# Three-stage block: mixed branches, state-space with forgetting attention, product-key experts

A Trainium2 kernel in Tile, and a series of changes to it. Each change is traced through the code, then its result is given.

The main loop streams weight chunks from HBM into three `wr` slots. ScalarE and VectorE, or GpSimd in VectorE's place where `catch` is given `G`, split each half chunk into a float32r high part `h` and low part `l`, and TensorE multiplies these with split activations into the `pm` banks. Side work such as convolution, gating, attention, top-k and gate building is written as Python generators on four lanes; `bg` steps them between the matmuls of each half chunk, and flags and `tasks.done` order them against the main stream. Each lane has one PSUM bank, `bg{lane}`, and scratch in pools that are opened and closed per block. Tile orders accesses to one tile in the order in which the code traces them, so what counts is the order in which the generators and the main stream reach each line.

## The inputs

The reference program's inputs, by name, type and shape:

~~~text
x: float32 [1, 256, 2048]
w_in: float32 [1, 2048, 18688]
pool_w: float32 [1, 4, 256, 256]
pool_scale: float32 [1, 1024]
sgu_ln_g: float32 [1, 1024]
sgu_ln_b: float32 [1, 1024]
sgu_w: float32 [1, 8, 128, 128]
sgu_b: float32 [1, 8, 128]
attn_sinks: float32 [1, 16]
rel_bias: float32 [32, 16]
conv_w: float32 [1, 31, 1024]
conv_b: float32 [1, 1024]
conv_ln_g: float32 [1, 1024]
conv_ln_b: float32 [1, 1024]
w_branch: float32 [1, 4, 1024, 2048]
w_out: float32 [1, 2048, 2048]
ln_g: float32 [1, 2048]
ln_b: float32 [1, 2048]
ln1_w_2: float32 [2048]
w_in_2: float32 [2048, 5664]
conv_w_2: float32 [4, 1536]
conv_b_2: float32 [1536]
dt_bias_2: float32 [16]
a_log_2: float32 [16]
d_skip_2: float32 [16]
ssd_norm_w_2: float32 [1024]
fox_f_bias_2: float32 [16]
w_out_2: float32 [2048, 2048]
ln2_w_2: float32 [2048]
peer_wq_2: float32 [2048, 2048]
peer_k1_2: float32 [8, 128, 128]
peer_k2_2: float32 [8, 128, 128]
peer_u_2: float32 [16384, 2048]
peer_v_2: float32 [16384, 2048]
lnf_w_2: float32 [2048]
~~~

## The kernel

This version passes the check below. Parts that the changes do not touch are left out, as marked.

~~~python
from contextlib import ExitStack
import concourse.bass as bass
import concourse.tile as tile
from concourse import mybir
F32 = mybir.dt.float32
FR = mybir.dt.float32r
U32 = mybir.dt.uint32
AF = mybir.ActivationFunctionType
OP = mybir.AluOpType
AX = mybir.AxisListType
PSUM = bass.MemoryType.PSUM
DRAM = bass.MemoryType.DRAM
P = 128
D = 2048
KT = 16
S = 256
ALPHA = 2.0 ** 0.25
NEG = -1e30
RAW_BUFS = 3
SPLIT_BUFS = 4
HALF = 1024
CONV_K = 31
POOL_GROUPS = 4
C_ID, C_TRI, C_ONE, C_IOTA, C_MASK, C_CORR, C_AVG = range(7)
PAR = {}
# ... lines 26 to 30 left out
N_PAR = _n
ROW = {}
_n = 0
for _name, _w in (("sgu_g", 1024), ("sgu_lb", 1024), ("sgu_b", 1024), ("ln_g", 2048), ("ln_b", 2048),
                  ("lnf", 2048), ("sinks", 16), ("dtf_bias", 32),
                  ("a_log", 16), ("d_skip", 16)):
    ROW[_name] = (_n, _w)
    _n += _w
N_ROW = _n
GO, WAIT, BLOCKED = 0, 1, 2
HORIZON = 5.0
SLACK = -0.5
RATE3 = 2.25
class Ctx:
    def __init__(self):
        self.t, self.eng = 0.0, None
class Tasks:
    def __init__(self, n):
        self.lanes = [None] * n
        self.queue = []
        self.done = set()
        self.clock = {"pe": 0.0, "dve": 0.0, "act": 0.0}
        self.main = Ctx()
        self.cur = self.main
        self.table = None
        self.now = 0
        self.budget = {"pe": 0.0, "dve": 0.0, "act": 0.0}
        self.rate = None
    def add(self, name, make):
        self.queue.append((name, make))
    def fill(self):
        for i, t in enumerate(self.lanes):
            if t is None and self.queue:
                name, make = self.queue.pop(0)
                self.lanes[i] = (name, make(i), Ctx())
# ... lines 66 to 76 left out
    def room(self):
        if self.rate:
            return self.budget["dve"] < 0 and self.budget["act"] < 0
        c = self.clock
        return max(c["dve"], c["act"]) < c["pe"] + HORIZON
    def tick(self):
# ... lines 83 to 86 left out
        for i in range(len(self.lanes)):
            first = True
            while self.lanes[i] is not None and self.room():
# ... lines 90 to 92 left out
                if self.step(i) != GO:
                    break
    def require(self, *names):
        n = 0
        need = [x for x in names if x not in self.done]
        while need:
            self.fill()
            live = [i for i, t in enumerate(self.lanes) if t is not None and t[0] in need]
            if not live:
                live = [i for i, t in enumerate(self.lanes) if t is not None]
            for i in live:
                self.step(i)
            need = [x for x in need if x not in self.done]
            n += 1
            assert n < 100000, need
    def charge(self, eng, cost):
        c = self.cur
        lag = 0.0 if c.eng is None else 0.25 if c.eng != eng else 0.125 if eng == "dve" else 0.0
        t = max(self.clock[eng], c.t + lag) + cost
        self.clock[eng] = t
        if c is not self.main:
            c.t, c.eng = t, eng
def size(ap):
    n = 1
    for d in ap.shape[1:]:
        n *= d
    return n
TABLES = {AF.Sigmoid: "sigmoid", AF.Exp: "exp", AF.Sqrt: "sqrt", AF.Gelu: "gelu"}
class Meter:
    def __init__(self, eng, tasks, which):
        self.eng, self.tasks, self.which = eng, tasks, which
# ... lines 124 to 153 left out
        def call(out, *a, **k):
            self.tasks.charge(self.which, self.cost(name, out, a, k))
            if self.tasks.rate:
                self.tasks.budget[self.which] += self.plain(name, out, a)
            return f(out, *a, **k)
        return call
def kern(tc, A, out):
    nc = tc.nc
    with ExitStack() as ctx:
        ctx.enter_context(tc.manual_schedule())
        _kern(tc, nc, ctx, A, out)
def _kern(tc, nc, ctx, A, out):
    tasks = Tasks(4)
    V, SC, G, PE = Meter(nc.vector, tasks, "dve"), Meter(nc.scalar, tasks, "act"), nc.gpsimd, Meter(nc.tensor, tasks, "pe")
    per = ctx.enter_context(tc.tile_pool(name="per", bufs=1))
    wraw = ctx.enter_context(tc.tile_pool(name="wraw", bufs=RAW_BUFS))
    wspl = ctx.enter_context(tc.tile_pool(name="wspl", bufs=SPLIT_BUFS))
    pm = ctx.enter_context(tc.tile_pool(name="pm", bufs=4, space=PSUM))
    pab = ctx.enter_context(tc.tile_pool(name="pab", bufs=1, space=PSUM))
    dram = ctx.enter_context(tc.tile_pool(name="dram", bufs=1, space=DRAM))
    XH = per.tile([P, KT, S], FR, name="XH")
    XL = per.tile([P, KT, S], FR, name="XL")
    X = [per.tile([P, D], F32, name=f"X{t}") for t in range(2)]
    cst = per.tile([P, 7, P], F32, name="cst")
    par = per.tile([P, N_PAR], F32, name="par")
    eps5 = per.tile([P, 1], F32, name="eps5")
    eps6 = per.tile([P, 1], F32, name="eps6")
    small = per.tile([P, 64], F32, name="small")
    Gd = dram.tile([P, 4, P, 64], F32, name="Gd")
    Ad = dram.tile([P, P, S], F32, name="Ad")
# ... lines 184 to 189 left out
    def pv(name, i=0, n=1):
        o, _ = PAR[name]
        return par[:, o + i:o + i + n]
    def row_ap(name):
        o, w = ROW[name]
        src = A["rows"]
        return bass.AP(tensor=src.tensor, offset=src.offset + o, ap=[[0, P], [1, w]])
    flags = {}
    state = {}
    def pA(lane):
        return pab.tile([P, 512], F32, name=f"bg{lane}")
    stream = []
    LOOK = SPLIT_BUFS - 1
    def add_chunks(src, idxs, fns, cols=D, pres=None):
        for n, i in enumerate(idxs):
            stream.append((src[i], cols, fns[n], pres[n] if pres else None))
    raws, splits = {}, {}
    def load(c):
        if c >= len(stream):
            return
        src, cols, _, _ = stream[c]
        t = wraw.tile([P, D], F32, name="wr")
        nc.sync.dma_start(t[:, :cols], src)
        raws[c] = t
    def split(hc, eng=None):
        c, half = divmod(hc, 2)
        if c >= len(stream):
            return
        n = stream[c][1] // 2
        r = raws[c][:, half * n:half * n + n]
        h = wspl.tile([P, HALF], FR, name="wh")
        l = wspl.tile([P, HALF], FR, name="wl")
        SC.copy(h[:, :n], r)
        (eng or V).tensor_sub(l[:, :n], r, h[:, :n].bitcast(F32))
        splits[hc] = (h, l, max(tasks.clock["dve"], tasks.clock["act"]))
        if half:
            load(c + RAW_BUFS)
    later = []
    def bg():
        now, later[:] = list(later), []
        for f in now:
            f()
        tasks.tick()
    def T_chunk(evac):
        def fn(half, hi, lo):
            h = hi.rearrange("p (k n) -> p k n", k=8)
            l = lo.rearrange("p (k n) -> p k n", k=8)
            if half == 0:
                state["tp"] = pm.tile([P, 512], F32, name="pm")
# ... lines 239 to 249 left out
    def N_chunk(kq, evac, korder=(0, 1, 2, 3), hold=False, lead=None):
        def fn(half, hi, lo):
            h = hi.rearrange("p (k n) -> p k n", k=2)
            l = lo.rearrange("p (k n) -> p k n", k=2)
            if kq == 0 and half == 0:
                state["np"] = [pm.tile([P, 512], F32, name="pm") for _ in range(2)]
# ... lines 256 to 279 left out
                    def ev():
                        for t in range(2):
                            evac(t, ps[t])
# ... lines 283 to 294 left out
    def catch(upto, eng=None):
        while state["next"] <= upto:
            split(state["next"], eng)
            state["next"] += 1
    pend = []
    def flush():
        while pend:
            pend.pop(0)()
    p1 = ExitStack()
    a1 = p1.enter_context(tc.tile_pool(name="a1", bufs=1))
    w1 = p1.enter_context(tc.tile_pool(name="w1", bufs=2))
    B4 = [a1.tile([P, 1024], F32, name=f"B4{i}") for i in range(4)]
    YH = a1.tile([P, 8, S], FR, name="YH")
    YL = a1.tile([P, 8, S], FR, name="YL")
    R = a1.tile([P, 8 * 286 + 8 * 272], F32, name="R")
    AP_ = R[:, :8 * 272].rearrange("p (j t) -> p j t", j=8)
    GLU = R[:, 8 * 272:].rearrange("p (j t) -> p j t", j=8)
    M = R[:, :KT * S].rearrange("p (j t) -> p j t", j=KT)
    CV = a1.tile([P, 8, S], F32, name="CV")
    GC = a1.tile([P, 8, S], F32, name="GC")
    VQ = a1.tile([P, D], F32, name="VQ")
    SV = VQ.rearrange("p (t c) -> p t c", t=2)
    Q = VQ.rearrange("p (j t) -> p j t", j=8)
    U_ = X[0].rearrange("p (j t) -> p j t", j=8)
    GA = X[1].rearrange("p (j t) -> p j t", j=8)
    kT = a1.tile([P, S], F32, name="kT")
    vN = a1.tile([P, 2, P], F32, name="vN")
    sk = a1.tile([P, 16], F32, name="sk")
    xt = A["xT"]
    xq = []
    def load_x(g):
        t = B4[g].rearrange("p (k t) -> p k t", k=4)
        nc.sync.dma_start(t, xt[:, g * 4:(g + 1) * 4])
        xq.append(t)
# ... lines 329 to 332 left out
    def start_split():
        for g in range(4):
            SC.copy(XH[:, g * 4:(g + 1) * 4], xq[g])
            V.tensor_sub(XL[:, g * 4:(g + 1) * 4], xq[g], XH[:, g * 4:(g + 1) * 4].bitcast(F32))
            if g < 2:
                catch(g)
    def sig_of(o):
        s = w1.tile([P, S], F32, name="sig", bufs=3)
        SC.activation(s, o, AF.Sigmoid)
        return s
    def ev_dgate_in(j):
        def f(o):
            state["sg"] = sig_of(o)
        return f
    def ev_dval(j):
        def f(o):
            V.tensor_tensor(GLU[:, j, 30:], o, state["sg"], op=OP.mult)
            flags["glu"] = j + 1
        return f
    def ev_v(n):
        def f(t, ps):
            SC.copy(SV[:, t, n * 512:(n + 1) * 512], ps)
            if n == 1 and t == 1:
                flags["v"] = True
        return f
    def ev_silu(dst):
        def f(o):
            s = sig_of(o)
            V.tensor_tensor(dst, o, s, op=OP.mult)
        return f
    def ev_u(j):
        def f(o):
            V.tensor_tensor(U_[:, j], o, U_[:, j], op=OP.mult)
            flags["u"] = j + 1
        return f
    def ev_a(j):
        def f(o):
            SC.copy(AP_[:, j, 16:], o)
            flags["a"] = j + 1
        return f
    def ev_agate(j):
        def f(o):
            ev_silu(GA[:, j])(o)
            flags["ag"] = j + 1
        return f
    def ev_k(o):
        SC.copy(kT, o)
    def ev_vv(o):
        t = w1.tile([P, S], F32, name="sig", bufs=3)
        SC.copy(t, o)
        def tr():
            p = pm.tile([P, 512], F32, name="pm")
            for i in range(2):
                PE.transpose(p[:, i * P:(i + 1) * P], t[:, i * P:(i + 1) * P], ident)
            SC.copy(vN, p[:, :S].rearrange("p (i c) -> p i c", i=2))
            flags["kv"] = True
        later.append(lambda: later.append(tr))
    def ev_q(j):
        def f(o):
            SC.copy(Q[:, j], o)
            flags["q"] = j + 1
        return f
    def ev_cgate(j):
        def f(o):
            ev_silu(GC[:, j])(o)
            flags["cg"] = j + 1
        return f
    def ev_dgate(j):
        def f(o):
            s = sig_of(o)
            V.tensor_tensor(s, o, s, op=OP.mult)
            V.tensor_tensor(CV[:, j], CV[:, j], s, op=OP.mult)
        return f
    def wait_flag(name, n=True):
        while flags.get(name, 0) < n:
            yield BLOCKED
    def conv_gen(ln):
# ... lines 410 to 421 left out
        for stat in range(2):
            yield WAIT
            p = pA(ln)
            for j in range(8):
                if stat == 0:
                    src = CV[:, j]
                else:
                    src = w1.tile([P, S], F32, name="sq", bufs=3)
# ... lines 430 to 432 left out
            m = w1.tile([P, S], F32, name="cm")
            if stat == 0:
                SC.copy(m, p[:, :S])
                yield WAIT
            else:
                SC.activation(m, p[:, :S], AF.Sqrt, bias=eps5)
                yield WAIT
                V.reciprocal(m, m)
            for h in range(4):
                V.tensor_tensor(CV[:, 2 * h:2 * h + 2], CV[:, 2 * h:2 * h + 2],
                                m[:, None, :].to_broadcast([P, 2, S]), op=OP.subtract if stat == 0 else OP.mult)
                yield GO
        for j in range(8):
            V.tensor_scalar(CV[:, j], CV[:, j], pv("conv_g", j), pv("conv_lb", j), op0=OP.mult, op1=OP.add)
            yield GO
        for j in range(8):
            s = w1.tile([P, S], F32, name="sig", bufs=3)
# ... lines 450 to 452 left out
            yield GO
    def sgu_gen(ln):
        lg, lb = B4[0], B4[1]
        nc.gpsimd.dma_start(lg, row_ap("sgu_g"))
        nc.gpsimd.dma_start(lb, row_ap("sgu_lb"))
        sb, wt = [B4[i].rearrange("p (a b) -> p a b", a=8) for i in (2, 3)]
        nc.gpsimd.dma_start(sb.rearrange("p a b -> p (a b)"), row_ap("sgu_b"))
        nc.gpsimd.dma_start(wt, A["sgu_wT"])
        G.affine_select(wt, wt, pattern=[[0, 8], [1, P]], compare_op=OP.is_ge, fill=0.0,
                        base=0, channel_multiplier=-1)
        yield from wait_flag("v")
        mv = w1.tile([P, 2, 4], F32, name="mv")
        for t in range(2):
            st = w1.tile([P, 2, 6], F32, name="st")
            for i in range(2):
                V.bn_stats(st[:, i], SV[:, t, i * 512:(i + 1) * 512])
            V.bn_aggr(mv[:, t, :2], st)
            SC.activation(mv[:, t, 2:3], mv[:, t, 1:2], AF.Sqrt, bias=eps5)
            yield WAIT
        for t in range(2):
            V.reciprocal(mv[:, t, 2:3], mv[:, t, 2:3])
            V.tensor_scalar(SV[:, t], SV[:, t], mv[:, t, 0:1], mv[:, t, 2:3], op0=OP.subtract, op1=OP.mult)
            yield GO
            for h in range(2):
                s = slice(h * 512, h * 512 + 512)
                V.tensor_tensor(SV[:, t, s], SV[:, t, s], lg[:, s], op=OP.mult)
                yield GO
                V.tensor_tensor(SV[:, t, s], SV[:, t, s], lb[:, s], op=OP.add)
                yield GO
        yield WAIT
        for h in range(8):
            yield from wait_flag("u", h + 1)
            p = pA(ln)
            for t in range(2):
                PE.matmul(p[:, t * P:(t + 1) * P], SV[:, t, h * P:(h + 1) * P], wt[:, h], start=True, stop=True)
            tmp = w1.tile([P, 2, P], F32, name="sq", bufs=3)
            V.tensor_tensor(tmp, p[:, :S].rearrange("p (t n) -> p t n", t=2),
                            sb[:, h, None, :].to_broadcast([P, 2, P]), op=OP.add)
            V.tensor_tensor(U_[:, h].rearrange("p (t n) -> p t n", t=2), tmp,
                            U_[:, h].rearrange("p (t n) -> p t n", t=2), op=OP.mult)
            yield WAIT
    def pool_gen(ln):
        while "sgu" not in tasks.done:
            yield BLOCKED
        for g in range(POOL_GROUPS):
# ... lines 498 to 503 left out
            while sh < w:
                nxt = w1.tile([P, 2, 272], F32, name="pl", bufs=2)
# ... lines 506 to 512 left out
            mix = w1.tile([P, 2, S], F32, name="mix", bufs=1)
# ... lines 514 to 527 left out
    def attn_gen(u):
        def make(ln):
# ... lines 530 to 545 left out
            L = band
            V.scalar_tensor_tensor(L, p, 0.125, band, op0=OP.mult, op1=OP.add)
            sm = w1.tile([P, 6, 4], F32, name=f"sm{ln}")
# ... lines 549 to 584 left out
    ATTN = [f"attn{u}" for u in range(12)]
# ... lines 586 to 601 left out
    for j in range(8):
        add_chunks(A["w_in"], [ci, ci + 1], [T_chunk(ev_q(j)), T_chunk(ev_cgate(j))])
        ci += 2
    def split_Y(src):
        for g in range(4):
            s = slice(2 * g, 2 * g + 2)
            SC.copy(YH[:, s], src[:, s])
            V.tensor_sub(YL[:, s], src[:, s], YH[:, s].bitcast(F32))
    gates = {}
    def ev_g(jj):
        def f(o):
            s = w1.tile([P, S], F32, name="gate", bufs=4)
            SC.activation(s, o, AF.Sigmoid)
            gates[jj] = s
        return f
    def wb_chunk(br, jj):
        def fn(half, hi, lo):
            h = hi.rearrange("p (k n) -> p k n", k=8)
            l = lo.rearrange("p (k n) -> p k n", k=8)
            o = pm.tile([P, 512], F32, name="pm")[:, :S]
# ... lines 622 to 627 left out
            def ev():
# ... lines 629 to 631 left out
                else:
                    t = w1.tile([P, S], F32, name="sq", bufs=3)
# ... lines 634 to 638 left out
    def pre_wb(br, jj):
        def f():
            while flags.get("cvt", 0) < 2 * (jj - 4) + 3 and "conv" not in tasks.done:
                tasks.step(0)
        return f if br == 0 and jj >= 4 else None
# ... lines 644 to 675 left out
    def split_M(a, b):
        for g in range(a, b, 2):
            s = slice(g, g + 2)
            SC.copy(XH[:, s], M[:, s])
            V.tensor_sub(XL[:, s], M[:, s], XH[:, s].bitcast(F32))
    st1 = [a1.tile([P, 4, 6], F32, name=f"st1{t}") for t in range(2)]
    def ev_wout(n):
        def f(t, ps):
            s = slice(n * 512, (n + 1) * 512)
            V.scalar_tensor_tensor(X[t][:, s], X[t][:, s], ALPHA, ps, op0=OP.mult, op1=OP.add)
            V.bn_stats(st1[t][:, n], X[t][:, s])
        return f
    def warm():
        SC.activation(small[:, 63:64], eps5, AF.Sqrt)
    def pre_wout():
        split_M(12, 14)
        flush()
        split_M(14, 16)
# ... lines 694 to 696 left out
    diag = [per.tile([P, P], F32, name=f"diag{t}") for t in range(2)]
    def rms_diag(t, ss):
        SC.activation(small[:, 10 + t:11 + t], ss, AF.Sqrt, bias=eps6, scale=1.0 / D)
        V.reciprocal(small[:, 12 + t:13 + t], small[:, 10 + t:11 + t])
        V.tensor_scalar(diag[t], ident, small[:, 12 + t:13 + t], None, op0=OP.mult)
# ... lines 702 to 723 left out
    def ln_last(t):
        rs = small[:, 6 + t:7 + t]
        s = slice(1536, 2048)
        SC.activation(X[t][:, s], X[t][:, s], AF.Identity, bias=small[:, 8 + t:9 + t], scale=rs)
        G.tensor_tensor(X[t][:, s], X[t][:, s], lng[:, s], op=OP.mult)
        G.tensor_tensor(X[t][:, s], X[t][:, s], lnb[:, s], op=OP.add)
# ... lines 730 to 740 left out
    def sum_sq(t):
        V.tensor_reduce(small[:, 14 + t:15 + t], small[:, 16 + 4 * t:20 + 4 * t], axis=AX.X, op=OP.add)
        return small[:, 14 + t:15 + t]
# ... lines 744 to 756 left out
    def boundary1b():
        to_T(1, "ln1_w")
        state["hold"] = False
        p1.close()
        block2()
    p2 = ExitStack()
    b2 = {}
    def block2():
        a2 = p2.enter_context(tc.tile_pool(name="a2", bufs=1))
        w2 = p2.enter_context(tc.tile_pool(name="w2", bufs=2))
        b2["w"] = w2
        b2["PX"] = a2.tile([P, 12, 259], F32, name="PX")
        b2["XS"] = a2.tile([P, 12, S], F32, name="XS")
        b2["xsN"] = a2.tile([P, 2, 1024], F32, name="xsN")
        b2["xdt"] = b2["xsN"]
        b2["ZN"] = a2.tile([P, 2, 1024], F32, name="ZN")
        b2["VN"] = a2.tile([P, 2, 1024], F32, name="VN")
# ... lines 774 to 776 left out
        b2["YF"] = a2.tile([P, 8, S], F32, name="YF")
        b2["dtf"] = a2.tile([P, 2, 32], F32, name="dtf")
        b2["sp"] = a2.tile([P, 6, 64], F32, name="sp")
        b2["af"] = a2.tile([P, 2, 32], F32, name="af")
        b2["cum"] = a2.tile([P, 2, 32], F32, name="cum")
        b2["tot"] = a2.tile([P, 16], F32, name="tot")
        b2["dec"] = a2.tile([P, 16], F32, name="dec")
        b2["ecu"] = a2.tile([P, 16], F32, name="ecu")
        b2["ea"] = a2.tile([P, 16], F32, name="ea")
        b2["ds"] = a2.tile([P, 16], F32, name="ds")
        b2["fb"] = a2.tile([P, 32], F32, name="fb")
        b2["CB"] = a2.tile([P, 2, 2, P], F32, name="CB")
        b2["BN"] = a2.tile([P, 2, P], F32, name="BN")
        b2["St"] = a2.tile([P, 2, 512], F32, name="St")
        b2["LS"] = [a2.tile([P, 512], F32, name=f"LS{i}") for i in range(4)]
        b2["RB"] = [a2.tile([P, 2, 384], F32, name=f"RB{i}") for i in range(4)]
# ... lines 793 to 796 left out
        b2["KZ"] = a2.tile([P, 2, 2, S], F32, name="KZ")
# ... lines 798 to 809 left out
    def ev_dtf(o):
        t = b2["LS"][3][:, :S]
        SC.copy(t[:32], o[:32])
        def tr():
            p = pm.tile([P, 512], F32, name="pm")
# ... lines 815 to 859 left out
    def ev_xbc(j, n):
        def f(o):
            SC.copy(b2["PX"][:, j, 3:], o)
            flags["xbc"] = n + 1
        return f
    XBC = [8, 9, 10, 11] + list(range(8))
    def xconv_gen(i):
        def make(ln):
            PX, XS, xsN, CB, BN = (b2[n] for n in ("PX", "XS", "xsN", "CB", "BN"))
            w2 = b2["w"]
            for n in range(i, 12, 4):
                j = XBC[n]
                yield from wait_flag("xbc", n + 1)
                for k in range(4):
                    w = pv("conv2_w", k * 12 + j)
                    src = PX[:, j, k:k + S]
                    if k == 0:
                        V.tensor_scalar(XS[:, j], src, w, pv("conv2_b", j), op0=OP.mult, op1=OP.add)
                    else:
                        V.scalar_tensor_tensor(XS[:, j], src, w, XS[:, j], op0=OP.mult, op1=OP.add)
                    yield GO
                s = b2["LS"][ln][:, :S]
                SC.activation(s, XS[:, j], AF.Sigmoid)
                yield WAIT
                V.tensor_tensor(XS[:, j], XS[:, j], s, op=OP.mult)
                flags["xs"] = flags.get("xs", 0) + (j >= 8)
                yield WAIT
                if j < 8:
                    p = pA(ln)
                    for t in range(2):
                        PE.transpose(p[:, t * P:(t + 1) * P], XS[:, j, t * P:(t + 1) * P], ident)
                    SC.copy(xsN[:, :, j * P:(j + 1) * P], p[:, :S].rearrange("p (t c) -> p t c", t=2))
                    flags["xsn"] = flags.get("xsn", 0) + 1
                    yield WAIT
                elif j < 10:
                    g = j - 8
                    p = pA(ln)
                    PE.transpose(p[:, :P], XS[:, j, :P], ident)
                    SC.copy(BN[:, g], p[:, :P])
                    yield WAIT
                if n == 3:
                    yield from wait_flag("xs", 4)
                    yield WAIT
                    p = pA(ln)
                    for t in range(2):
                        for g in range(2):
# ... lines 906 to 912 left out
    def hb(ap):
        return ap.rearrange("p (h d) -> p h d", d=64)
    def bc(ap, n=16):
        return ap[:, :, None].to_broadcast([P, n, 64])
    def state_gen(ln):
# ... lines 918 to 939 left out
        for g in range(2):
            p = pA(ln)
            PE.matmul(p, XS[:, 10 + g, P:], St[:, g], start=True, stop=True)
            tmp = b2["LS"][ln]
            V.tensor_tensor(hb(tmp), hb(p), bc(b2["ecu"][:, g * 8:(g + 1) * 8], 8), op=OP.mult)
            V.tensor_tensor(Y[:, 1, g * 512:(g + 1) * 512], Y[:, 1, g * 512:(g + 1) * 512], tmp, op=OP.add)
            yield WAIT
        flags["yoff"] = True
    def ydiag_gen(n):
        t, hq = n % 2, n // 2
        def make(ln):
            af, cum, CB, Y = b2["af"], b2["cum"], b2["CB"], b2["Y"]
            yield from wait_flag("yoff")
            p = pA(ln)
            for i in range(4):
                h = hq * 4 + i
                PE.matmul(p[:, i * P:(i + 1) * P], af[:, t, h:h + 1].to_broadcast([P, P]), tri,
                          start=True, stop=True)
            L = b2["LS"][ln].rearrange("p (a b) -> p a b", a=4)
            for i in range(4):
                h = hq * 4 + i
                V.tensor_scalar(L[:, i], p[:, i * P:(i + 1) * P], cum[:, t, h:h + 1], 0.0,
                                op0=OP.subtract, op1=OP.min)
            SC.activation(L, L, AF.Exp)
            yield WAIT
            V.tensor_tensor(L, L, CB[:, t, hq // 2, None, :].to_broadcast([P, 4, P]), op=OP.mult)
            yield WAIT
            p = pA(ln)
            for i in range(4):
                h = hq * 4 + i
                PE.matmul(p[:, i * 64:(i + 1) * 64], L[:, i], b2["xdt"][:, t, h * 64:(h + 1) * 64],
                          start=True, stop=True)
            ys = Y[:, t, hq * S:(hq + 1) * S]
            V.tensor_tensor(ys, ys, p[:, :S], op=OP.add)
            yield WAIT
        return make
    def ynorm_gen(g, t):
        def make(ln):
# ... lines 978 to 984 left out
            ss = b2["w"].tile([P, 2], F32, name=f"ss2{ln}")
# ... lines 986 to 1003 left out
    def ev_q2(j):
        def f(o):
            if j >= 2 and ("fq", j - 2) not in flags:
                tasks.require(f"fox{j - 2}")
            t = b2["w"].tile([P, S], F32, name="q2")
            SC.copy(t, o)
            qk[j] = t
        return f
    def ev_k2(j):
        def f(o):
            kz = b2["KZ"][:, j % 2]
            SC.copy(kz[:64, 0], o[:64])
            SC.copy(kz[64:, 1], o[64:])
            flags["k2"] = j + 1
        return f
    def ev_z(n):
        def f(t, ps):
            s = b2["w"].tile([P, 512], F32, name="t2")
            SC.activation(s, ps, AF.Sigmoid)
            V.tensor_tensor(b2["ZN"][:, t, n * 512:(n + 1) * 512], ps, s, op=OP.mult)
            flags["z"] = n + t
        return f
    def ev_vf(n):
        def f(t, ps):
            SC.copy(b2["VN"][:, t, n * 512:(n + 1) * 512], ps)
        return f
    def fox_gen(j):
        def make(ln):
            w2, af, cum, VN, YF = b2["w"], b2["af"], b2["cum"], b2["VN"], b2["YF"]
            yield from wait_flag("cum")
            rb = b2["RB"][ln]
            p = pA(ln)
            for i in range(2):
                h = 16 + 2 * j + i
                fb = [af[:, t, h:h + 1].to_broadcast([P, P]) for t in range(2)]
                c = i * S
                PE.matmul(p[:, c:c + P], fb[0], tri, start=True, stop=True)
                PE.matmul(p[:, c + P:c + S], fb[1], tri, start=True, stop=False)
                PE.matmul(p[:, c + P:c + S], fb[0], ones, start=False, stop=True)
            for i in range(2):
                h = 16 + 2 * j + i
                SC.activation(rb[:, i, :P], p[:, i * S:i * S + P], AF.Identity, scale=-1.0, bias=cum[:, 0, h:h + 1])
                SC.activation(rb[:, i, P:], p[:, i * S:(i + 1) * S], AF.Identity, scale=-1.0, bias=cum[:, 1, h:h + 1])
            for c in (0, 256):
                G.tensor_tensor(rb[:, :, c:c + P], rb[:, :, c:c + P], cmask[:, None, :].to_broadcast([P, 2, P]),
                                op=OP.add)
            yield WAIT
            yield from wait_flag("k2", j + 1)
            qt, kz = qk[j], b2["KZ"][:, j % 2]
            for blk in range(2):
                nk = P * (blk + 1)
                p = pA(ln)
                PE.matmul(p[:, :2 * nk], qt[:, blk * P:(blk + 1) * P], kz[:, :, :nk], start=True, stop=True)
                if blk == 1:
                    flags["fq", j] = True
                L = b2["LS"][ln].rearrange("p (i k) -> p i k", i=2)
                V.scalar_tensor_tensor(L[:, :, :nk], p[:, :2 * nk].rearrange("p (i k) -> p i k", i=2), 0.125,
                                       rb[:, :, :P] if blk == 0 else rb[:, :, P:], op0=OP.mult, op1=OP.add)
                sm = w2.tile([P, 3, 2], F32, name=f"smf{ln}")
                V.tensor_reduce(sm[:, 0], L[:, :, :nk], axis=AX.X, op=OP.max)
                V.tensor_scalar(sm[:, 0], sm[:, 0], -1.0, None, op0=OP.mult)
                for i in range(2):
                    SC.activation(L[:, i, :nk], L[:, i, :nk], AF.Exp, bias=sm[:, 0, i:i + 1],
                                  accum_out=sm[:, 1, i:i + 1])
                yield WAIT
# ... lines 1069 to 1071 left out
                yield WAIT
                p = pA(ln)
                for b in range(blk + 1):
                    for i in range(2):
                        c = (b * 2 + i) * P
                        PE.transpose(p[:, c:c + P], L[:, i, b * P:(b + 1) * P], ident)
                pt = b2["LS"][ln]
                SC.copy(pt[:, :2 * nk], p[:, :2 * nk])
                yield WAIT
                p = pA(ln)
                for i in range(2):
                    h = 2 * j + i
# ... lines 1084 to 1105 left out
    def pre_wout2():
        tasks.require(*[f"fox{j}" for j in range(8)])
        split_y(8, 16)
        flush()
    def split_y(g0, g1):
        YS, YF = b2["YS"], b2["YF"]
# ... lines 1112 to 1116 left out
    def pre_wout2b(g):
        def f():
            tasks.require(f"yn{g}0", f"yn{g}1")
            split_y(4 * g, 4 * g + 4)
        return f
    def ev_wout2(n):
        def f(t, ps):
            s = slice(n * 512, (n + 1) * 512)
            V.tensor_tensor(X[t][:, s], X[t][:, s], ps, op=OP.add)
            junk = b2["w"].tile([P, 512], F32, name="t2")
            SC.activation(junk, X[t][:, s], AF.Square, accum_out=small[:, 16 + 4 * t + n:17 + 4 * t + n])
# ... lines 1128 to 1148 left out
    def block3():
        w6 = p3.enter_context(tc.tile_pool(name="w6", bufs=2))
        b3["ast"] = w6
        a3 = p3a.enter_context(tc.tile_pool(name="a3", bufs=1))
        w3 = p3a.enter_context(tc.tile_pool(name="w3", bufs=2))
        b3["w"] = w3
        tasks.rate = RATE3
        b3["keys"] = a3.tile([P, 16, P], F32, name="keys")
        nc.gpsimd.dma_start(b3["keys"], A["keys"])
        b3["V"] = [a3.tile([P, 16, 16], F32, name=f"Vt{t}") for t in range(2)]
        b3["I"] = [a3.tile([P, 16, 16], F32, name=f"It{t}") for t in range(2)]
        b3["sc"] = [a3.tile([P, 8, 16], F32, name=f"sc{t}") for t in range(2)]
        b3["pa"] = [a3.tile([P, 2, 8, 16], F32, name=f"pos{t}") for t in range(2)]
        b3["p3"] = [a3.tile([P, 3, P], F32, name=f"p3{t}") for t in range(2)]
        b3["t3"] = [a3.tile([P, 3, P], F32, name=f"t3{t}") for t in range(2)]
        b3["stg"] = a3.tile([P, P, 64], F32, name="stg")
        for h in range(8):
            tasks.add(f"top{h}", top_gen(h))
        for t in range(2):
# ... lines 1168 to 1171 left out
    def ev_wq(c):
        def f(o):
            t = b3["w"].tile([P, S], F32, name="qp", bufs=3)
            SC.copy(t, o)
            def score():
                p = pm.tile([P, 512], F32, name="pm")
                for i in range(2):
                    PE.matmul(p[:, i * P:(i + 1) * P], t[:, i * P:(i + 1) * P], b3["keys"][:, c],
                              start=True, stop=True)
                s = b3["stg"].rearrange("p a b -> p (a b)")[:, c * S:(c + 1) * S].rearrange("p (t n) -> p t n", t=2)
                SC.copy(s, p[:, :S].rearrange("p (t n) -> p t n", t=2))
                scores[c] = s
                flags["wq"] = c + 1
            later.append(lambda: later.append(score))
        return f
    def top16(src, n, vals, iu, w3, tag):
        r = w3.tile([P, n], F32, name=tag, bufs=1)
        V.max(vals[:, 0:8], src)
        V.max_index(iu[:, 0:8], vals[:, 0:8], src)
        yield GO
        V.match_replace(r, vals[:, 0:8], src, -3.0e38)
        V.max(vals[:, 8:16], r)
        V.max_index(iu[:, 8:16], vals[:, 8:16], r)
        yield GO
    def top_gen(h):
        def make(ln):
            w3 = b3["w"]
            yield from wait_flag("wq", 2 * h + 2)
            yield WAIT
            for t in range(2):
                for half in range(2):
                    c = 2 * h + half
                    iu = w3.tile([P, 16], U32, name=f"iu{ln}")
                    yield from top16(scores[c][:, t], P, b3["V"][t][:, c], iu, w3, f"tr{ln}")
                    V.tensor_copy(b3["I"][t][:, c], iu)
                cand = w3.tile([P, 16, 16], F32, name=f"cand{ln}", bufs=1)
                V.tensor_tensor(cand, b3["V"][t][:, 2 * h, :, None].to_broadcast([P, 16, 16]),
                                b3["V"][t][:, 2 * h + 1, None, :].to_broadcast([P, 16, 16]), op=OP.add)
                iu = w3.tile([P, 16], U32, name=f"iu{ln}")
                yield from top16(cand.rearrange("p a b -> p (a b)"), S, b3["sc"][t][:, h], iu, w3, f"tc{ln}")
                ab = w3.tile([P, 2, 16], U32, name=f"ab{ln}")
                V.tensor_scalar(ab[:, 0], iu, 4, None, op0=OP.logical_shift_right)
                V.tensor_scalar(ab[:, 1], iu, 15, None, op0=OP.bitwise_and)
                V.tensor_copy(b3["pa"][t][:, :, h], ab)
                yield GO
        return make
    def sel_gen(t):
        def make(ln):
            w3 = b3["w"]
            while not all(f"top{h}" in tasks.done for h in range(8)):
                yield BLOCKED
            eq = b3["stg"].rearrange("p a b -> p (a b)")[:, 4096 + t * 512:4608 + t * 512].rearrange(
                "p (h a b) -> p h a b", h=2, a=16)
            io16 = iota[:, None, None, :16].to_broadcast([P, 2, 16, 16])
            for half in range(2):
                for hq in range(4):
                    hs = slice(2 * hq, 2 * hq + 2)
                    V.tensor_tensor(eq, b3["pa"][t][:, half, hs, :, None].to_broadcast([P, 2, 16, 16]), io16,
                                    op=OP.is_equal)
                    yield GO
                    iv = b3["I"][t].rearrange("p (h f) k -> p h f k", f=2)[:, hs, half]
                    V.tensor_tensor(eq, eq, iv[:, :, None, :].to_broadcast([P, 2, 16, 16]), op=OP.mult)
                    yield GO
                    V.tensor_reduce(b3["p3"][t][:, half].rearrange("p (h k) -> p h k", h=8)[:, hs], eq,
                                    axis=AX.X, op=OP.add)
                    yield GO
            g = b3["p3"][t][:, 2].rearrange("p (h k) -> p h k", h=8)
            sc = b3["sc"][t]
            V.tensor_tensor(g, sc, sc[:, :, 0:1].to_broadcast([P, 8, 16]), op=OP.subtract)
            SC.activation(g, g, AF.Exp)
            sm = w3.tile([P, 8], F32, name="gs")
            yield WAIT
            V.tensor_reduce(sm, g, axis=AX.X, op=OP.add)
            V.reciprocal(sm, sm)
            V.tensor_tensor(g, g, sm[:, :, None].to_broadcast([P, 8, 16]), op=OP.mult)
            yield WAIT
            p = pA(ln)
            for i in range(3):
                PE.transpose(p[:, i * P:(i + 1) * P], b3["p3"][t][:, i], ident)
            SC.copy(b3["t3"][t], p[:, :384].rearrange("p (a c) -> p a c", a=3))
            yield WAIT
        return make
    def g_gen(ln):
        w3 = b3["w"]
        stg = b3["stg"]
        todo = None
        def finish(todo):
            a, b, q = todo
            p = pA(ln)
            for i in range(4):
                PE.matmul(p[:, i * P:(i + 1) * P], a[:, i], b[:, i], start=True, stop=True)
            SC.copy(stg[:, :, q * 4:q * 4 + 4].rearrange("p i t -> p t i"), p.rearrange("p (t i) -> p t i", t=4))
        for t in range(2):
            while f"sel{t}" not in tasks.done:
                yield BLOCKED
            t3 = b3["t3"][t]
            for hf in range(2):
                for q in range(17):
                    if todo is not None:
                        finish(todo)
                        todo = None
                    if q < 16:
                        a = w3.tile([P, 4, P], F32, name="ga")
                        b = w3.tile([P, 4, P], F32, name="gb")
                        for i in range(4):
                            n = hf * 64 + q * 4 + i
                            V.tensor_scalar(a[:, i], iota, t3[:, 0, n:n + 1], None, op0=OP.is_equal)
                            V.tensor_scalar(b[:, i], iota, t3[:, 1, n:n + 1], t3[:, 2, n:n + 1],
                                            op0=OP.is_equal, op1=OP.mult)
                        todo = (a, b, q)
                    yield WAIT
                for q in range(4):
                    s = slice(q * 32, q * 32 + 32)
                    nc.gpsimd.dma_start(Gd[:, 2 * t + hf, s], stg[:, s])
                    for _ in range(4):
                        yield WAIT
    def close_gen(ln):
        while "G" not in tasks.done:
            yield BLOCKED
        p3a.close()
        b4["w"] = p4.enter_context(tc.tile_pool(name="w5", bufs=2))
        prep(0)
        prep(1)
        yield WAIT
    def ev_U(i):
        def f(o):
            if i % 8 == 0:
                state["ast"] = b3["ast"].tile([P, 8, S], F32, name="ast")
            SC.activation(state["ast"][:, i % 8], o, AF.Gelu)
            if i % 8 == 7:
                nc.gpsimd.dma_start(Ad[:, i - 7:i + 1], state["ast"])
        return f
    add_chunks(A["wq"], range(16), [T_chunk(ev_wq(c)) for c in range(16)],
# ... lines 1305 to 1308 left out
    def prep(b):
        if b >= 16:
            return
        def gen(ln):
            w = b4["w"]
            a = w.tile([P, 8, S], F32, name="at")
            g = w.tile([P, 4, 8, 64], F32, name="gt")
            nc.gpsimd.dma_start(a, Ad[:, 8 * b:8 * b + 8])
            nc.gpsimd.dma_start(g, Gd[:, :, 8 * b:8 * b + 8])
            for _ in range(5):
                yield WAIT
# ... lines 1320 to 1324 left out
            h = w.tile([P, 8, S], FR, name="whh")
            l = w.tile([P, 8, S], FR, name="whl")
            for q in range(4):
                s = slice(2 * q, 2 * q + 2)
                SC.copy(h[:, s], a[:, s])
                V.tensor_sub(l[:, s], a[:, s], h[:, s].bitcast(F32))
                yield GO
            b4["W", b] = (h, l)
        tasks.add(f"prep{b}", gen)
    def pre_V(b):
        def f():
            if b == 0:
                flush()
                tasks.require("closeG")
            tasks.require(f"prep{b}")
            if b:
                prep(b + 1)
            if b == 14:
                b4["lnf"] = b4["w"].tile([P, D], F32, name="lnf", bufs=1)
                nc.gpsimd.dma_start(b4["lnf"], row_ap("lnf"))
                warm()
        return f
    def V_chunk(b, n, kh):
        def fn(half, hi, lo):
# ... lines 1349 to 1351 left out
            if kh == 0 and half == 0:
                state["vp"] = [pm.tile([P, 512], F32, name="pm") for _ in range(2)]
            ps = state["vp"]
            def part(t, kh, half, h, l):
                ts = slice(t * P, (t + 1) * P)
                for kk in range(2):
                    i = kh * 4 + half * 2 + kk
                    PE.matmul(ps[t], wh[:, i, ts], h[:, kk], start=i == 0, stop=False)
                    PE.matmul(ps[t], wl[:, i, ts], h[:, kk], start=False, stop=False)
                    PE.matmul(ps[t], wh[:, i, ts], l[:, kk], start=False, stop=i == 7)
# ... lines 1362 to 1364 left out
            def ev(t):
                V.tensor_tensor(X[t][:, s], X[t][:, s], ps[t], op=OP.add)
                if b == 15:
                    junk = b4["w"].tile([P, 512], F32, name="junk")
# ... lines 1369 to 1386 left out
    last = []
    def finish(t):
        ss = sum_sq(t)
        r = small[:, 12 + t:13 + t]
        SC.activation(small[:, 10 + t:11 + t], ss, AF.Sqrt, bias=eps6, scale=1.0 / D)
        V.reciprocal(r, small[:, 10 + t:11 + t])
        o = out[t * P:(t + 1) * P]
        SC.activation(X[t][:, :512], X[t][:, :512], AF.Copy, scale=r)
        nc.scalar.dma_start(o[:, :512], X[t][:, :512])
        V.tensor_scalar(X[t][:, 512:1536], X[t][:, 512:1536], r, None, op0=OP.mult)
        nc.sync.dma_start(o[:, 512:1536], X[t][:, 512:1536])
        V.scalar_tensor_tensor(X[t][:, 1536:], X[t][:, 1536:], r, b4["lnf"][:, 1536:], op0=OP.mult, op1=OP.mult)
        nc.sync.dma_start(o[:, 1536:], X[t][:, 1536:])
    vi = 0
    for b in range(16):
        for n in range(4):
            for half in range(2):
                add_chunks(A["v"], [vi], [V_chunk(b, n, half)],
                           pres=[pre_V(b) if n == 0 and half == 0 else None])
                vi += 1
    load_x(0)
    load(0)
    for g in range(1, 4):
        load_x(g)
    load(1)
    nc.sync.dma_start(par, A["params"])
    load(2)
    nc.sync.dma_start(cst, A["consts"])
    nc.sync.dma_start(sk, row_ap("sinks"))
    start_split()
    catch(LOOK - 1)
# ... lines 1418 to 1440 left out
    def T_form(w, nk=KT):
        n = w.shape[1] // P
        return w.reshape(nk, P, n, P).transpose(2, 1, 0, 3).reshape(n, P, nk * P)
    def N_form(w):
        n = w.shape[1] // 512
        return w.reshape(4, 4, P, n, 512).transpose(3, 0, 2, 1, 4).reshape(n * 4, P, 2048)
# ... lines 1447 to 1452 left out
    def il(o1, o2, n=8, p=None):
        c1 = w[:, o1:o1 + 1024] if p is None else w[:, o1 + p]
        c2 = w[:, o2:o2 + 1024] if p is None else w[:, o2 + p]
        t = np.stack([T_form(c1), T_form(c2)], 1)
        return t.reshape(16, P, 2048)
# ... lines 1458 to 1490 left out
    def tp(v):
        return v.reshape(-1, P).T
# ... lines 1493 to 1527 left out
def kernel(**inputs):
# ... lines 1529 to 1533 left out
    A = {k: nc.dram_tensor(k, v.shape, mybir.dt.from_np(v.dtype), kind="ExternalInput").ap()
         for k, v in arrays.items()}
    out = nc.dram_tensor("out", (S, D), F32, kind="ExternalOutput").ap()
# ... lines 1537 to 1541 left out
~~~

## The check

Each version is built for the chip and then run in the instruction-level simulator with its race detector on. The run must end, and the outputs must be finite and agree with the reference within bounds. A version can fail by a data race (a PSUM bank conflict among them), a semaphore race, a deadlock, NaN or inf, wrong values, a read of memory that it has not written, or a refusal by the build. The simulator fills memory that was never written with NaN and refuses most reads of bytes that still belong to an earlier tile. Tile gives a tile its slot at its first write; tiles of one tag take their slots in the order in which the code first writes them, while other ready work may be reordered; a deadlock over slots is found when the kernel is built.

## Change 1, to the kernel above

~~~diff
--- before.py
+++ after.py
@@ -41,6 +41,7 @@
 HORIZON = 5.0
 SLACK = -0.5
 RATE3 = 2.25
+GW = 3
 class Ctx:
     def __init__(self):
         self.t, self.eng = 0.0, None
@@ -1161,6 +1162,7 @@
         b3["pa"] = [a3.tile([P, 2, 8, 16], F32, name=f"pos{t}") for t in range(2)]
         b3["p3"] = [a3.tile([P, 3, P], F32, name=f"p3{t}") for t in range(2)]
         b3["t3"] = [a3.tile([P, 3, P], F32, name=f"t3{t}") for t in range(2)]
+        b3["gs"] = [a3.tile([P, 2, P], FR, name=f"gs{t}") for t in range(2)]
         b3["stg"] = a3.tile([P, P, 64], F32, name="stg")
         for h in range(8):
             tasks.add(f"top{h}", top_gen(h))
@@ -1204,7 +1206,8 @@
                     iu = w3.tile([P, 16], U32, name=f"iu{ln}")
                     yield from top16(scores[c][:, t], P, b3["V"][t][:, c], iu, w3, f"tr{ln}")
                     V.tensor_copy(b3["I"][t][:, c], iu)
-                cand = w3.tile([P, 16, 16], F32, name=f"cand{ln}", bufs=1)
+                cand = b3["stg"].rearrange("p a b -> p (a b)")[:, (16 + ln) * S:(17 + ln) * S].rearrange(
+                    "p (a b) -> p a b", a=16)
                 V.tensor_tensor(cand, b3["V"][t][:, 2 * h, :, None].to_broadcast([P, 16, 16]),
                                 b3["V"][t][:, 2 * h + 1, None, :].to_broadcast([P, 16, 16]), op=OP.add)
                 iu = w3.tile([P, 16], U32, name=f"iu{ln}")
@@ -1220,7 +1223,7 @@
             w3 = b3["w"]
             while not all(f"top{h}" in tasks.done for h in range(8)):
                 yield BLOCKED
-            eq = b3["stg"].rearrange("p a b -> p (a b)")[:, 4096 + t * 512:4608 + t * 512].rearrange(
+            eq = b3["keys"][:, 8 + 4 * t:12 + 4 * t].rearrange("p a b -> p (a b)").rearrange(
                 "p (h a b) -> p h a b", h=2, a=16)
             io16 = iota[:, None, None, :16].to_broadcast([P, 2, 16, 16])
             for half in range(2):
@@ -1248,43 +1251,71 @@
             p = pA(ln)
             for i in range(3):
                 PE.transpose(p[:, i * P:(i + 1) * P], b3["p3"][t][:, i], ident)
-            SC.copy(b3["t3"][t], p[:, :384].rearrange("p (a c) -> p a c", a=3))
+            t3, gs = b3["t3"][t], b3["gs"][t]
+            SC.copy(t3, p[:, :384].rearrange("p (a c) -> p a c", a=3))
+            SC.copy(gs[:, 0], t3[:, 2])
+            V.tensor_sub(gs[:, 1], t3[:, 2], gs[:, 0].bitcast(F32))
             yield WAIT
         return make
     def g_gen(ln):
         w3 = b3["w"]
         stg = b3["stg"]
         todo = None
-        def finish(todo):
+        def finish(todo, h):
             a, b, q = todo
-            p = pA(ln)
-            for i in range(4):
-                PE.matmul(p[:, i * P:(i + 1) * P], a[:, i], b[:, i], start=True, stop=True)
-            SC.copy(stg[:, :, q * 4:q * 4 + 4].rearrange("p i t -> p t i"), p.rearrange("p (t i) -> p t i", t=4))
+            p = pA(2 * (q % 2) + h)
+            for i in range(2):
+                PE.matmul(p[:, i * S:(i + 1) * S], a[:, 2 * h + i],
+                          b[:, 2 * h + i].rearrange("p f c -> p (f c)"), start=True, stop=True)
+            pv_ = p.rearrange("p (t f i) -> p t f i", t=2, f=2)
+            n = q * 4 + 2 * h
+            o = stg[:, :, n:n + 2].rearrange("p i t -> p t i")
+            SC.copy(o, pv_[:, :, 0])
+            V.tensor_tensor(o, o, pv_[:, :, 1], op=OP.add)
         for t in range(2):
             while f"sel{t}" not in tasks.done:
                 yield BLOCKED
-            t3 = b3["t3"][t]
+            t3, gs = b3["t3"][t], b3["gs"][t]
+            tasks.rate = 4.0
+            def onehot(hf, q):
+                n0 = hf * 64 + q * 4
+                m = b3["keys"][:, :4]
+                a = w3.tile([P, 4, P], FR, name="ga")
+                it = iota[:, None].to_broadcast([P, 4, P])
+                x = b3["keys"][:, 4:8]
+                G.tensor_tensor(x, it, t3[:, 0, n0:n0 + 4, None].to_broadcast([P, 4, P]), op=OP.subtract)
+                SC.activation(x, x, AF.Square)
+                SC.activation(a, x, AF.Relu, bias=1.0, scale=-1.0)
+                V.tensor_tensor(m, it, t3[:, 1, n0:n0 + 4, None].to_broadcast([P, 4, P]), op=OP.is_equal)
+                return a, m
+            def gated(hf, q, m):
+                n0 = hf * 64 + q * 4
+                b = w3.tile([P, 4, 2, P], FR, name="gb")
+                g2 = gs[:, :, n0:n0 + 4].bitcast(F32).rearrange("p f t -> p t f")
+                V.tensor_tensor(b, m[:, :, None].to_broadcast([P, 4, 2, P]),
+                                g2[:, :, :, None].to_broadcast([P, 4, 2, P]), op=OP.mult)
+                return b
             for hf in range(2):
+                nxt = onehot(hf, 0)
+                yield WAIT
                 for q in range(17):
                     if todo is not None:
-                        finish(todo)
+                        finish(todo, 0)
+                        finish(todo, 1)
                         todo = None
                     if q < 16:
-                        a = w3.tile([P, 4, P], F32, name="ga")
-                        b = w3.tile([P, 4, P], F32, name="gb")
-                        for i in range(4):
-                            n = hf * 64 + q * 4 + i
-                            V.tensor_scalar(a[:, i], iota, t3[:, 0, n:n + 1], None, op0=OP.is_equal)
-                            V.tensor_scalar(b[:, i], iota, t3[:, 1, n:n + 1], t3[:, 2, n:n + 1],
-                                            op0=OP.is_equal, op1=OP.mult)
-                        todo = (a, b, q)
-                    yield WAIT
+                        a, m = nxt
+                        todo = (a, gated(hf, q, m), q)
+                        yield WAIT
+                        if q < 15:
+                            nxt = onehot(hf, q + 1)
+                        yield WAIT
                 for q in range(4):
                     s = slice(q * 32, q * 32 + 32)
                     nc.gpsimd.dma_start(Gd[:, 2 * t + hf, s], stg[:, s])
-                    for _ in range(4):
+                    for _ in range(GW):
                         yield WAIT
+        tasks.rate = RATE3
     def close_gen(ln):
         while "G" not in tasks.done:
             yield BLOCKED
@@ -1335,6 +1366,7 @@
         def f():
             if b == 0:
                 flush()
+                tasks.require("G")
                 tasks.require("closeG")
             tasks.require(f"prep{b}")
             if b:
~~~

The change builds the expert one-hots in batches with float32r split gates, moves `cand` into `stg` and `eq` into `keys`, and lets `finish` use all four `bg` tags. Two things are to be checked: whether every `score` and `sel_gen` read of a `keys` slice precedes its reuse as scratch, and whether `pA(2 * (q % 2) + h)` takes no bank another lane still needs.

`score` multiplies by `b3["keys"][:, c]` and then sets `flags["wq"] = c + 1`. `top_gen(7)` waits for `wq` to reach 16 and `sel_gen` waits for all eight `top{h}`, so the reads of all 16 key slices are traced before the first write of `eq`, and Tile holds that write behind them. `eq` takes slices 8 to 11 for `t` 0 and 12 to 15 for `t` 1. `g_gen` takes 0 to 3 for `m` and 4 to 7 for `x`, so a running `sel1` shares no slice with it. `gated` reads `m` before `onehot(hf, q + 1)` rewrites it. `cand` lies in `stg` columns 4096 to 5119, past the 16 × 256 score columns.

Each `bg` tag has one slot, and `finish` names all four. `top_gen` takes none. `sel_gen` and `finish` call `pA`, run TensorE and read the result with no `yield` between, so no lane is suspended while holding a bank. Inside a bank the two matmuls fill columns 0:256 and 256:512, each with `start=True, stop=True`; nothing accumulates across them.

Verdict: it passes the check.

Result: the version passed the check.

## Change 2, to the kernel above

~~~diff
--- before.py
+++ after.py
@@ -209,7 +209,12 @@
             return
         src, cols, _, _ = stream[c]
         t = wraw.tile([P, D], F32, name="wr")
-        nc.sync.dma_start(t[:, :cols], src)
+        if c:
+            nc.sync.dma_start(t[:, :cols], src)
+        else:
+            nc.sync.dma_start(t[:, :HALF], src[:, :HALF])
+            load_x(1)
+            nc.sync.dma_start(t[:, HALF:], src[:, HALF:])
         raws[c] = t
     def split(hc, eng=None):
         c, half = divmod(hc, 2)
@@ -453,11 +458,13 @@
             yield GO
     def sgu_gen(ln):
         lg, lb = B4[0], B4[1]
-        nc.gpsimd.dma_start(lg, row_ap("sgu_g"))
-        nc.gpsimd.dma_start(lb, row_ap("sgu_lb"))
+        for _ in range(10):
+            yield WAIT
+        nc.sync.dma_start(lg, row_ap("sgu_g"))
+        nc.sync.dma_start(lb, row_ap("sgu_lb"))
         sb, wt = [B4[i].rearrange("p (a b) -> p a b", a=8) for i in (2, 3)]
-        nc.gpsimd.dma_start(sb.rearrange("p a b -> p (a b)"), row_ap("sgu_b"))
-        nc.gpsimd.dma_start(wt, A["sgu_wT"])
+        nc.sync.dma_start(sb.rearrange("p a b -> p (a b)"), row_ap("sgu_b"))
+        nc.sync.dma_start(wt, A["sgu_wT"])
         G.affine_select(wt, wt, pattern=[[0, 8], [1, P]], compare_op=OP.is_ge, fill=0.0,
                         base=0, channel_multiplier=-1)
         yield from wait_flag("v")
~~~

The change splits the first weight load in two with `load_x(1)` between the halves, and issues the `sgu_gen` loads later and from `nc.sync`. Two things are to be checked: whether the `sgu_gen` loads into `B4` land only after `start_split` has read those tiles, and whether `xq[g]` is group `g` of four contraction tiles for each `g` that `start_split` reads.

`start_split` reads the `B4` tiles through `xq` with `SC.copy` and `V.tensor_sub`. The calls that stand before it, `load_x`, `load` and the loads of `par`, `cst` and `sk`, step no task, and `catch` inside it splits and loads weights and steps none either. The body of `sgu_gen` runs only when its lane is stepped, and it now yields ten times first. Its four loads are therefore traced after those reads, and Tile makes each DMA wait for the readers of its tile, on the sync queue as on any other. This place holds.

`load_x(g)` appends its tile to `xq`. `load_x(0)` appends group 0. `load(0)` takes the `else` branch and calls `load_x(1)`. The loop `for g in range(1, 4):` is unchanged and calls `load_x(1)`, `load_x(2)` and `load_x(3)`. `xq` then holds groups 0, 1, 1, 2, 3, five entries. `start_split` indexes 0 to 3, so `XH[:, 8:12]` and `XL[:, 8:12]` receive group 1 in place of group 2, and `XH[:, 12:16]` receives group 2. `start_split` does not read group 3, and every projection of the input sums wrong products over half its contraction.

Verdict: it gives wrong values.

Result: the version gave wrong values.

~~~text
output 0 (1, 256, 2048): relative error 7.847e-01 (under 2e-2 is asked for); farthest at (0, 100, 794): 8.695140838623047 for -25.411212921142578
~~~

## Change 3, on top of change 1

This one passes the check and is taken as given; a later change starts from it.

~~~diff
--- before.py
+++ after.py
@@ -210,7 +210,12 @@
             return
         src, cols, _, _ = stream[c]
         t = wraw.tile([P, D], F32, name="wr")
-        nc.sync.dma_start(t[:, :cols], src)
+        if c:
+            nc.sync.dma_start(t[:, :cols], src)
+        else:
+            nc.sync.dma_start(t[:, :HALF], src[:, :HALF])
+            load_x(1)
+            nc.sync.dma_start(t[:, HALF:], src[:, HALF:])
         raws[c] = t
     def split(hc, eng=None):
         c, half = divmod(hc, 2)
@@ -454,11 +459,13 @@
             yield GO
     def sgu_gen(ln):
         lg, lb = B4[0], B4[1]
-        nc.gpsimd.dma_start(lg, row_ap("sgu_g"))
-        nc.gpsimd.dma_start(lb, row_ap("sgu_lb"))
+        for _ in range(10):
+            yield WAIT
+        nc.sync.dma_start(lg, row_ap("sgu_g"))
+        nc.sync.dma_start(lb, row_ap("sgu_lb"))
         sb, wt = [B4[i].rearrange("p (a b) -> p a b", a=8) for i in (2, 3)]
-        nc.gpsimd.dma_start(sb.rearrange("p a b -> p (a b)"), row_ap("sgu_b"))
-        nc.gpsimd.dma_start(wt, A["sgu_wT"])
+        nc.sync.dma_start(sb.rearrange("p a b -> p (a b)"), row_ap("sgu_b"))
+        nc.sync.dma_start(wt, A["sgu_wT"])
         G.affine_select(wt, wt, pattern=[[0, 8], [1, P]], compare_op=OP.is_ge, fill=0.0,
                         base=0, channel_multiplier=-1)
         yield from wait_flag("v")
@@ -879,6 +886,7 @@
                     else:
                         V.scalar_tensor_tensor(XS[:, j], src, w, XS[:, j], op0=OP.mult, op1=OP.add)
                     yield GO
+                yield WAIT
                 s = b2["LS"][ln][:, :S]
                 SC.activation(s, XS[:, j], AF.Sigmoid)
                 yield WAIT
@@ -961,6 +969,7 @@
                 h = hq * 4 + i
                 V.tensor_scalar(L[:, i], p[:, i * P:(i + 1) * P], cum[:, t, h:h + 1], 0.0,
                                 op0=OP.subtract, op1=OP.min)
+            yield WAIT
             SC.activation(L, L, AF.Exp)
             yield WAIT
             V.tensor_tensor(L, L, CB[:, t, hq // 2, None, :].to_broadcast([P, 4, P]), op=OP.mult)
@@ -1036,11 +1045,10 @@
             p = pA(ln)
             for i in range(2):
                 h = 16 + 2 * j + i
-                fb = [af[:, t, h:h + 1].to_broadcast([P, P]) for t in range(2)]
                 c = i * S
-                PE.matmul(p[:, c:c + P], fb[0], tri, start=True, stop=True)
-                PE.matmul(p[:, c + P:c + S], fb[1], tri, start=True, stop=False)
-                PE.matmul(p[:, c + P:c + S], fb[0], ones, start=False, stop=True)
+                for t in range(2):
+                    PE.matmul(p[:, c + t * P:c + t * P + P], cum[:, t, h:h + 1].to_broadcast([P, P]), ident,
+                              start=True, stop=True)
             for i in range(2):
                 h = 16 + 2 * j + i
                 SC.activation(rb[:, i, :P], p[:, i * S:i * S + P], AF.Identity, scale=-1.0, bias=cum[:, 0, h:h + 1])
@@ -1063,6 +1071,7 @@
                 sm = w2.tile([P, 3, 2], F32, name=f"smf{ln}")
                 V.tensor_reduce(sm[:, 0], L[:, :, :nk], axis=AX.X, op=OP.max)
                 V.tensor_scalar(sm[:, 0], sm[:, 0], -1.0, None, op0=OP.mult)
+                yield WAIT
                 for i in range(2):
                     SC.activation(L[:, i, :nk], L[:, i, :nk], AF.Exp, bias=sm[:, 0, i:i + 1],
                                   accum_out=sm[:, 1, i:i + 1])
@@ -1438,7 +1447,7 @@
                 vi += 1
     load_x(0)
     load(0)
-    for g in range(1, 4):
+    for g in range(2, 4):
         load_x(g)
     load(1)
     nc.sync.dma_start(par, A["params"])
~~~

## Change 4, on top of change 3

~~~diff
--- before.py
+++ after.py
@@ -1045,10 +1045,11 @@
             p = pA(ln)
             for i in range(2):
                 h = 16 + 2 * j + i
+                fb = [af[:, t, h:h + 1].to_broadcast([P, P]) for t in range(2)]
                 c = i * S
-                for t in range(2):
-                    PE.matmul(p[:, c + t * P:c + t * P + P], cum[:, t, h:h + 1].to_broadcast([P, P]), ident,
-                              start=True, stop=True)
+                PE.matmul(p[:, c:c + P], fb[0], tri, start=True, stop=True)
+                PE.matmul(p[:, c + P:c + S], fb[1], tri, start=True, stop=False)
+                PE.matmul(p[:, c + P:c + S], fb[0], ones, start=False, stop=True)
             for i in range(2):
                 h = 16 + 2 * j + i
                 SC.activation(rb[:, i, :P], p[:, i * S:i * S + P], AF.Identity, scale=-1.0, bias=cum[:, 0, h:h + 1])
~~~

The change makes `fox_gen` compute its row sums again from `af` with `tri` and `ones`, in place of `cum` with `ident`. Two things are to be checked: whether the `start` and `stop` flags leave every column range of `p` with exactly its own sum, and whether `af` still holds the values from which `cum` was formed when `fox_gen` reads it.

`pA(ln)` is one bank of 512 columns. For `i` 0 the three matmuls write 0:128 with `start=True, stop=True`, then 128:256 with `start=True, stop=False`, then 128:256 with `start=False`; for `i` 1 the ranges are 256:384 and 384:512. The PSUM page of the Trainium skill states that a group's first matmul clears the written bits of the whole bank on its quadrants but leaves the data. TensorE completes matmuls in program order, and each adding matmul directly follows the `start` of its own columns, so its bits are set and it adds. Finished ranges lose only bits. The first range holds block 0's `tri` sum, the second block 1's `tri` sum plus block 0's total through `ones`.

`b2["af"]` is a tile of its own, `[P, 2, 32]`, apart from `cum`. `fox_gen` reads heads 16 to 31 after `wait_flag("cum")`. The printed kernel, stated to pass, makes these same reads behind that same wait, and none of the diffs leading here writes `af`. `ydiag_gen` likewise sums `af` with `tri` against `cum`.

Verdict: it passes the check.

Result: the version passed the check.

## Change 5, on top of change 1

~~~diff
--- before.py
+++ after.py
@@ -1206,7 +1206,7 @@
                     iu = w3.tile([P, 16], U32, name=f"iu{ln}")
                     yield from top16(scores[c][:, t], P, b3["V"][t][:, c], iu, w3, f"tr{ln}")
                     V.tensor_copy(b3["I"][t][:, c], iu)
-                cand = b3["stg"].rearrange("p a b -> p (a b)")[:, (16 + ln) * S:(17 + ln) * S].rearrange(
+                cand = b3["stg"].rearrange("p a b -> p (a b)")[:, ln * S:(ln + 1) * S].rearrange(
                     "p (a b) -> p a b", a=16)
                 V.tensor_tensor(cand, b3["V"][t][:, 2 * h, :, None].to_broadcast([P, 16, 16]),
                                 b3["V"][t][:, 2 * h + 1, None, :].to_broadcast([P, 16, 16]), op=OP.add)
~~~

The change moves each lane's `cand` scratch in `top_gen` from columns `(16 + ln) * S` of `stg` to columns `ln * S`. Two things are to be checked: whether every `scores[c]` slice in those columns has had its last `top16` read before `cand` is written, and whether `cand` stays unwritten by `score` and other lanes until both passes of its own `top16` have read it.

`score` puts `scores[c]` in `stg` columns `c * S` to `(c + 1) * S`: 128 columns for `t` 0, then 128 for `t` 1. `cand` on lane `ln` now covers all 256 columns of `scores[ln]`. `fill` pops the queue into free lanes from 0 upward, and `block3` adds `top0` first, so with the lanes free `top0` runs with `ln` 0. With `t` 0 it reads `scores[0][:, 0]` and `scores[1][:, 0]`, then writes `cand` over columns 0 to 255. With `t` 1 it calls `top16` on `scores[0][:, 1]`, columns 128 to 255, which now hold pair sums of the first 128 tokens. Lane 1 would hit `scores[1]`, which `top0` reads.

`score(0)` and `score(1)` were traced before `top0` passed `wait_flag("wq", 2)`, so nothing restores the scores. For the same reason no `score` overwrites this `cand`, and the other lanes' `cand` columns are disjoint, so the second place holds. Tile orders the write after the earlier reads and before the later one, so there is no race: head 0 gets false top values and indices in `b3["V"][1]` and `b3["I"][1]`, and tokens 128 to 255 select wrong experts.

Verdict: it gives wrong values.

Result: the version gave wrong values.

~~~text
output 0 (1, 256, 2048): relative error 8.918e-02 (under 2e-2 is asked for); farthest at (0, 128, 1046): -18.73213768005371 for -6.838022232055664
~~~
